# A change to a kernel

A Trainium2 kernel in raw Bass. Each change is traced through the code before it is run; then its result is given, and at the end why.

## The inputs

From the reference program:

~~~python
D_MODEL = 1024
BATCH = 1
SEQ = 1024
DEPTH = 1
D_MIX = 2 * D_MODEL
D_SSM = D_MIX // 2
SSM_HEAD_DIM = 64
SSM_HEADS = D_SSM // SSM_HEAD_DIM
SSM_GROUPS = 2
SSM_HEADS_PER_GROUP = SSM_HEADS // SSM_GROUPS
D_STATE = 128
D_CONV = 5
CHUNK = 128
D_XBC = D_SSM + 2 * SSM_GROUPS * D_STATE
D_ATTN = D_MIX - D_SSM
ATTN_HEADS = 8
ATTN_HEAD_DIM = D_ATTN // ATTN_HEADS // 2
ATTN_V_DIM = 2 * ATTN_HEAD_DIM
Q_BLOCK = 128
D_IN_PROJ = D_SSM + D_XBC + 2 * SSM_HEADS + 4 * D_ATTN
ALPHA = (2.0 * DEPTH) ** 0.25
BETA = (8.0 * DEPTH) ** -0.25
LN_EPS = 1e-5
RMS_EPS = 1e-5
_first_inputs = first_inputs
_narrow_inputs = first_inputs
CHUNK_2 = 64
D_MIX_2 = D_MODEL
HEAD_DIM = 64
GROUP_W = D_MIX_2 // 4
A_GROUPS = GROUP_W // HEAD_DIM
A_BLOCK = 128
B_HEADS = GROUP_W // HEAD_DIM
B_PREV_CHUNKS = 8
B_BAND = (B_PREV_CHUNKS + 1) * CHUNK_2
REL_CLIP = 128
C_HEADS = GROUP_W // HEAD_DIM
IDX_HEADS = 8
IDX_DIM = 64
TOPK_MAX = 256
T5_BUCKETS = 32
T5_MAX_DIST = 128
N_MEM = 256
def setup_inputs(seed=0):
    out = dict(first_inputs(seed))
    for name, value in second_inputs(seed + 1).items():
        if name != "x":
            out[name + "_2"] = value
    for name, value in third_inputs(seed + 2).items():
        if name != "x":
            out[name + "_3"] = value
    return out
def setup_inputs(seed=0):
    import zlib
    import numpy as np
    out = dict(_drawn_inputs(seed))
    spreads = {}
    factors = {'sinks_3': 2.82, 'norm_mlp_g_3': 2.714}
    for name, (base, spread) in spreads.items():
        noise = np.random.default_rng([zlib.crc32(name.encode()), seed]).standard_normal(out[name].shape)
        drawn = base * np.exp(spread * noise) if base else spread * noise
        out[name] = __import__('jax').numpy.asarray(drawn.astype(out[name].dtype))
    for name, factor in factors.items():
        out[name] = (out[name] * factor).astype(out[name].dtype)
    return out
~~~

## The kernel

This version passes the check below. Parts that the changes do not touch are left out, as marked.

~~~python
import math
from contextlib import ExitStack
import concourse.bass as bass
from concourse import mybir
P = 128
D = 1024
S = 1024
ST = S // P
KT = D // P
F32 = mybir.dt.float32
F32R = mybir.dt.float32r
ALU = mybir.AluOpType
# ... lines 13 to 58 left out
TAKEN_OVER = {
# ... lines 60 to 66 left out
    "wn_sc": ("conv_silu", 12), "wn_shift": ("conv_turned", 10), "wn_exp": ("conv_out", 10), "wn_turned": ("sc_tri", 16),
    "wn_copied": ("sc_exp", 16), "wn_av": ("sc_M", 16), "wn_y": ("sc_y", 16), "wn_ms": ("sc_yadd", 16), "wn_root": ("sc_yn", 8),
    "wn_z": ("sc_ms", 8), "wn_den": ("sc_rms", 8), "wn_sink": ("qk_hi", 32), "wn_sunk": ("qk_lo", 32),
# ... lines 70 to 76 left out
    def at(self, name, n):
        return self[name], n + (TAKEN_OVER[name][1] if name in TAKEN_OVER else 0)
# ... lines 79 to 85 left out
    def __init__(self, S, name, lanes, order=()):
        self.sems, self.values, self.n = [S[f"{name}{i}"] for i in range(lanes)], [0] * lanes, 0
        self.order = list(order)
        self.at = {x: (self.sems[i % lanes], 16 * (i // lanes + 1)) for i, x in enumerate(self.order)}
# ... lines 90 to 97 left out
        self.at[name] = (self.sems[lane], self.values[lane])
# ... lines 99 to 102 left out
        self.nc, self.prefix, self.at, self.end = nc, prefix, start, end
# ... lines 104 to 130 left out
def natural(pe, out, xT, st, w, c0, n, more=()):
# ... lines 132 to 157 left out
def norm_scale(K, v, s, out, src, g, b):
    K.vs.mark(v.reciprocal(s[:, 14:15], s[:, 14:15]))
    K.vs.mark(v.scalar_tensor_tensor(out, src, s[:, 12:13], g, ALU.subtract, ALU.mult))
# ... lines 161 to 166 left out
def square_scale(K, v, s, out, src, g):
    K.vs.mark(v.reciprocal(s[:, 1:2], s[:, 1:2]))
# ... lines 169 to 179 left out
    sp, S, L, dr, m = K.sp, K.S, K.loads, K.dr, K.p1
# ... lines 181 to 195 left out
    for st in range(1, 5):
# ... lines 197 to 211 left out
    a, S, m = K.a, K.S, K.p1
# ... lines 213 to 216 left out
def split_lo(K, item):
    v, S, m = K.v, K.S, K.p1
    v.wait_ge(S["nw_hi"], item + 1)
    v.tensor_tensor(m.wlo[item % 4], m.stage[item % 2], m.whi[item % 4], ALU.subtract).then_inc(S["nw_lo"], 1)
def dve_norm(K):
    v, S, m = K.v, K.S, K.p1
# ... lines 223 to 225 left out
    def front(st):
        v.wait_ge(*K.loads[("x", st)])
        norm_stats(K, v, K.stat[st], m.x[st % 3]).then_inc(S["ln_var"], 1)
    def turned_lo(st):
        v.wait_ge(S["ln_hi"], st + 1)
        cols = slice(st * P, (st + 1) * P)
        v.tensor_tensor(K.hTlo[:, :, cols], by_k(K.pair[3]), K.hThi[:, :, cols], ALU.subtract).then_inc(S["ln_lo"], 1)
# ... lines 233 to 240 left out
    def normed(st):
# ... lines 242 to 247 left out
        s, h = K.stat[st], m.h[st % 3]
        K.vs.mark(v.scalar_tensor_tensor(h, m.x[st % 3], s[:, 12:13], m.ln_g, ALU.subtract, ALU.mult))
# ... lines 250 to 258 left out
    for st in range(1, ST):
# ... lines 260 to 266 left out
        w, st = n // ST, n % ST
        if st in (2, 4) and w + 1 < len(NAT) and 2 * (w + 1) + (st == 4) >= 4:
# ... lines 269 to 272 left out
    a, S, m = K.a, K.S, K.p1
# ... lines 274 to 280 left out
    for st in range(ST):
# ... lines 282 to 285 left out
        if st in (4, 5):
# ... lines 287 to 290 left out
        w, st = n // ST, n % ST
# ... lines 292 to 297 left out
    pe, S, m = K.pe, K.S, K.p1
    pe.wait_ge(*K.loads["eye"])
    def job(n, part):
        w, st = n // ST, n % ST
# ... lines 302 to 331 left out
def pool_norm(K):
    g, S, m = K.g, K.S, K.p1
# ... lines 334 to 340 left out
    for st in range(ST):
        g.wait_ge(S["ln_var"], st + 1)
        s = K.stat[st][:, 14:15]
# ... lines 344 to 356 left out
    for st in range(ST - 3, ST):
# ... lines 358 to 379 left out
def dve_item(K, n):
# ... lines 381 to 383 left out
    K.v.tensor_tensor(K.it_lo[n % 2], K.it_stage[n % 2], K.it_hi[n % 2], ALU.subtract).then_inc(K.S["it_lo"], 1)
# ... lines 385 to 395 left out
    sp, S, L, dr, m = K.sp, K.S, K.loads, K.dr, K.p2
# ... lines 397 to 414 left out
    pe, S, m = K.pe, K.S, K.p2
# ... lines 416 to 458 left out
def act_conv(K):
    a, S, m = K.a, K.S, K.p2
# ... lines 461 to 469 left out
    for r in range(14):
# ... lines 471 to 498 left out
        if r == 2:
# ... lines 500 to 502 left out
            a.activation(u, u, ACT.Exp, scale=-1.0).then_inc(S["dt_u"], 1)
            a.wait_ge(*K.loads["A_log0"])
            a.wait_ge(*K.loads["A_log1"])
            a.activation(K.A32, K.A32, ACT.Exp).then_inc(S["A_exp"], 1)
        if r == 8:
            a.wait_ge(S["cum_sub"], 1)
            a.activation(K.carry, K.bank[7][:, 0:256].rearrange("p (s n) -> p s n", s=ST), ACT.Exp).then_inc(S["steps"], 1)
            a.activation(K.to_end, K.to_end, ACT.Exp).then_inc(S["steps"], 1)
            a.activation(K.from_start, K.cum, ACT.Exp).then_inc(S["steps"], 1)
def dve_conv(K):
    v, S, vs, m = K.v, K.S, K.vs, K.p2
    def then(instruction):
        vs.mark(instruction)
        v.wait_ge(vs.sem, vs.n)
# ... lines 517 to 526 left out
    def time_steps():
        v.wait_ge(S["dt_u"], 1)
        then(v.tensor_scalar(z, u, 2.0, None, ALU.add))
        then(v.reciprocal(z, z))
        then(v.tensor_tensor(z, z, u, ALU.mult))
        then(v.tensor_tensor(z2, z, z, ALU.mult))
        then(v.tensor_scalar(dt, z2, 1.0 / 19, 1.0 / 17, ALU.mult, ALU.add))
        for n in range(15, 0, -2):
            then(v.tensor_tensor(dt, dt, z2, ALU.mult))
            then(v.tensor_scalar(dt, dt, 1.0 / n, None, ALU.add))
            if n in (13, 7, 3):
                yield
        then(v.tensor_tensor(dt, dt, z, ALU.mult))
        then(v.tensor_scalar(V, V, 0.0, None, ALU.max))
        then(v.scalar_tensor_tensor(dt, dt, 2.0, V, ALU.mult, ALU.add))
        v.wait_ge(S["A_exp"], 1)
        then(v.tensor_scalar(K.A32, K.A32, -1.0, None, ALU.mult))
# ... lines 544 to 547 left out
    for r in range(12):
        tile = CONV_TILES[r]
        if r == 8:
            v.wait_ge(S["cum_mm"], 1)
            sums = K.bank[6][:, 0:256].rearrange("p (d s h) -> p s d h", d=2, s=ST)
            then(v.tensor_copy(K.cum.rearrange("p s (d h) -> p s d h", d=2), sums))
            v.tensor_tensor(K.to_end, K.bank[7][:, 0:256].rearrange("p (s n) -> p s n", s=ST), K.cum, ALU.subtract).then_inc(S["cum_sub"], 1)
# ... lines 555 to 561 left out
        for j in range(TAPS):
            tap = K.convw[:, tile, j:j + 1]
            if j == 0:
                then(v.tensor_scalar(acc, raw[:, 0:S_LEN], tap, None, ALU.mult))
            elif j < TAPS - 1:
                then(v.scalar_tensor_tensor(acc, raw[:, j:j + S_LEN], tap, acc, ALU.mult, ALU.add))
# ... lines 568 to 584 left out
    g, S, m = K.g, K.S, K.p2
# ... lines 586 to 603 left out
        at = []
# ... lines 605 to 613 left out
    pe, S = K.pe, K.S
# ... lines 615 to 626 left out
    a, S, qk = K.a, K.S, K.p3.qk
# ... lines 628 to 636 left out
def dve_quarters(K, ks):
    v, S = K.v, K.S
    for k in ks:
        x = k // 2
        if k % 2:
# ... lines 642 to 645 left out
            if k // 4 % 2 == 0:
                v.scalar_tensor_tensor(lo, K.bank[x % 2], HD ** -0.5, hi, ALU.mult, ALU.subtract).then_inc(S["qk_lo"], 1)
            else:
                v.tensor_tensor(lo, K.bank[x % 2], hi, ALU.subtract).then_inc(S["qk_lo"], 1)
# ... lines 650 to 652 left out
    sp, S, L, m = K.sp, K.S, K.loads, K.p3
# ... lines 654 to 701 left out
    pe, S, m = K.pe, K.S, K.p3
# ... lines 703 to 708 left out
    pe, S, m = K.pe, K.S, K.p3
# ... lines 710 to 794 left out
def act_scan(K):
    a, S, m = K.a, K.S, K.p3
# ... lines 797 to 805 left out
    def exps(c, gr):
# ... lines 807 to 810 left out
        a.activation(m.E.rearrange("p h l -> p (h l)"), K.pair[1], ACT.Exp).then_inc(S["sc_exp"], 1)
    def diagonal(c):
        a.wait_ge(S["sc_rms"], c + 1)
        for gr in range(GROUPS):
            last = a.activation(m.diag[gr], K.eye, ACT.Copy, scale=K.stat[c][:, 2 + gr:3 + gr])
# ... lines 816 to 824 left out
    a.activation(K.lam[:, 0:2], K.lam[:, 0:2], ACT.Exp).then_inc(S["lam_exp"], 1)
# ... lines 826 to 850 left out
def pool_scan(K):
    g, S, m = K.g, K.S, K.p3
# ... lines 853 to 889 left out
    for c in range(ST + 1):
        if c < ST - 1:
            scaled(ST + c)
        if c:
            s = K.stat[c - 1][:, 2:4]
# ... lines 895 to 904 left out
    v, S, lq = K.v, K.S, K.p4.lq
# ... lines 906 to 909 left out
def lambda_sum(K):
    v, lam = K.v, K.lam
    v.wait_ge(K.S["lam_exp"], 1)
    K.vs.mark(v.tensor_tensor(lam[:, 2:3], lam[:, 1:2], lam[:, 0:1], ALU.subtract))
    v.wait_ge(K.vs.sem, K.vs.n)
    K.vs.mark(v.tensor_scalar(lam[:, 2:3], lam[:, 2:3], -LAM_INIT, None, ALU.add))
def dve_scan(K):
    v, S, vs, m = K.v, K.S, K.vs, K.p3
    conv_over(K, v)
    def then(instruction):
        vs.mark(instruction)
        v.wait_ge(vs.sem, vs.n)
# ... lines 922 to 926 left out
    def faded(use, ch, d):
        v.wait_ge(S["sc_m"], K.misc_order.index(use) + 1)
        then(v.tensor_tensor(flat(m.state), flat(m.state), per_head(K.carry, ch, d), ALU.mult))
# ... lines 930 to 958 left out
    def gated(c):
        y, s = m.y[c % 2], K.stat[c]
        v.wait_ge(S["sc_yadd"], 2 * c + 2)
        v.wait_ge(*K.loads[("zg", c)])
        then(v.tensor_tensor(y, y, m.zg, ALU.mult))
# ... lines 964 to 969 left out
    vs.mark(v.tensor_tensor(K.below, K.lower, K.eye, ALU.subtract))
    vs.mark(v.tensor_tensor(K.above, K.upper, K.eye, ALU.subtract))
    v.wait_ge(S["dtA_hi"], 1)
    v.wait_ge(vs.sem, vs.n)
    v.tensor_tensor(K.dtA_lo, K.dtA, K.dtA_hi, ALU.subtract).then_inc(S["dtA_lo"], 1)
# ... lines 975 to 997 left out
    for c in range(ST + 1):
# ... lines 999 to 1011 left out
        if c < ST:
# ... lines 1013 to 1017 left out
            if c:
                v.wait_ge(S["sc_misc"], K.misc_order.index(("off", c)) + 1)
                then(v.tensor_tensor(m.y[c % 2], m.y[c % 2], m.yb, ALU.add))
# ... lines 1021 to 1033 left out
    S = K.S
# ... lines 1035 to 1044 left out
    sp, S, L, dr, m = K.sp, K.S, K.loads, K.dr, K.p4
# ... lines 1046 to 1078 left out
    pe, S, m = K.pe, K.S, K.p4
# ... lines 1080 to 1131 left out
def act_att(K):
    a, S, m = K.a, K.S, K.p4
    for r in range(UNITS + 6):
        u = r - 4
        if 0 <= u < UNITS:
# ... lines 1137 to 1139 left out
            a.activation(m.junk, K.bank[u % 2][:, 0:P], ACT.Square, accum_out=K.stat[u % 12][:, 7:8]).then_inc(S["att_sq"], 1)
# ... lines 1141 to 1146 left out
        for i, mp in enumerate((m.map0[r % 3], m.map1[r % 2])):
            if r < UNITS:
                s = K.stat[r % 12]
                a.wait_ge(S["att_shift"], 2 * r + i + 1)
                a.activation(mp, mp, ACT.Exp, bias=s[:, i:i + 1], scale=-1.0, accum_out=s[:, 2 + i:3 + i]).then_inc(S["att_exp"], 1)
# ... lines 1152 to 1160 left out
def dve_att(K):
    v, S, vs, m = K.v, K.S, K.vs, K.p4
    def then(instruction):
        vs.mark(instruction)
        v.wait_ge(vs.sem, vs.n)
    for r in range(UNITS + 6):
        if r < UNITS:
            h, t = r // ST, r % ST
            if t == 0:
# ... lines 1170 to 1173 left out
                then(v.tensor_scalar(m.dist, m.dist, 0.5 if h else -0.5, None, ALU.mult))
            x0 = S_LEN - P - t * P
            s = K.stat[r % 12]
# ... lines 1177 to 1184 left out
        if 0 <= u < UNITS:
            s = K.stat[u % 12]
# ... lines 1187 to 1189 left out
        if 0 <= u < UNITS:
            s, m0, m1 = K.stat[u % 12], m.map0[u % 3], m.map1[u % 2]
            v.wait_ge(S["att_exp"], 2 * u + 2)
            vs.mark(v.reciprocal(s[:, 4:5], s[:, 3:4]))
            then(v.tensor_scalar(s[:, 6:7], s[:, 2:3], s[:, 2:3], LN_EPS, ALU.mult, ALU.mult))
            then(v.scalar_tensor_tensor(s[:, 5:6], s[:, 4:5], s[:, 2:3], K.lam[:, 2:3], ALU.mult, ALU.mult))
            v.scalar_tensor_tensor(m0, m1, s[:, 5:6], m0, ALU.mult, ALU.add).then_inc(S["att_mix"], 1)
        u = r - 4
        if 0 <= u < UNITS:
# ... lines 1199 to 1206 left out
            v.scalar_tensor_tensor(m.out[u % 2], K.bank[u % 2][:, 0:P], K.stat[u % 12][:, 8:9], gate_place(K, h)[:, t], ALU.mult, ALU.mult).then_inc(S["att_y"], 1)
        if 0 <= r - GROUP_ROUND - 2 < 6:
            dve_group_step(K, *divmod(r - GROUP_ROUND - 2, 3))
def pool_att(K):
    g, S, m = K.g, K.S, K.p4
    for u in range(UNITS + 1):
        if u < UNITS:
            s = K.stat[u % 12][:, 8:9]
# ... lines 1215 to 1224 left out
    S = K.S
# ... lines 1226 to 1232 left out
    sp, S, L, m = K.sp, K.S, K.loads, K.p5
# ... lines 1234 to 1241 left out
        for st in range(4 * sh, 4 * sh + 4):
# ... lines 1243 to 1249 left out
    a, S, m = K.a, K.S, K.p5
# ... lines 1251 to 1273 left out
def dve_group_step(K, g, step):
    v, S, m = K.v, K.S, K.p5
    if step == 2:
        v.wait_ge(S["og_hi"], 2 * g + 2)
        v.tensor_tensor(m.ylo[g % 2], m.ystage[g % 2], m.yhi[g % 2], ALU.subtract).then_inc(S["og_lo"], 1)
# ... lines 1279 to 1285 left out
    if g % 8 < 4:
        last = v.scalar_tensor_tensor(out, src, K.gssm[:, i:i + 1], hi, ALU.mult, ALU.subtract)
    else:
        last = v.tensor_tensor(out, src, hi, ALU.subtract)
# ... lines 1290 to 1292 left out
    sp, S, L, m = K.sp, K.S, K.loads, K.p5
# ... lines 1294 to 1304 left out
    for st in range(4, ST):
# ... lines 1306 to 1312 left out
    pe, S, m = K.pe, K.S, K.p5
# ... lines 1314 to 1328 left out
    pe, S, m = K.pe, K.S, K.p5
# ... lines 1330 to 1370 left out
    a, S, m = K.a, K.S, K.p5
# ... lines 1372 to 1391 left out
def pool_out1(K):
    g, S, m = K.g, K.S, K.p5
    att_over(K, g)
    for st in range(ST):
        for i in range(2):
            g.wait_ge(S[("pj_var", "pj_var2")[i]], st + 1)
            s = K.stat[(2 * st + i) % 12][:, 14:15]
# ... lines 1399 to 1401 left out
def dve_out1(K):
    v, S, vs, m = K.v, K.S, K.vs, K.p5
# ... lines 1404 to 1408 left out
    def first(st):
        r, s = m.r[st % 4], K.stat[(2 * st) % 12]
# ... lines 1411 to 1415 left out
        vs.mark(v.scalar_tensor_tensor(r, r, s[:, 12:13], m.g, ALU.subtract, ALU.mult))
# ... lines 1417 to 1419 left out
    def second(st):
        r, s, h2 = m.r[st % 4], K.stat[(2 * st + 1) % 12], m.h2[st % 4]
# ... lines 1422 to 1426 left out
        vs.mark(v.scalar_tensor_tensor(h2, r, s[:, 12:13], m.g2, ALU.subtract, ALU.mult))
# ... lines 1428 to 1430 left out
    def low(st):
        cols = slice(st * P, (st + 1) * P)
        v.wait_ge(S["pj_hT"], st + 1)
        v.tensor_tensor(K.h2lo[:, :, cols], by_k(turn_pair(K, st)), K.h2hi[:, :, cols], ALU.subtract).then_inc(S["pj_hlo"], 1)
# ... lines 1435 to 1441 left out
        for norm, st in NORMS1.get(g, ()):
# ... lines 1443 to 1480 left out
    for st in range(4, ST):
# ... lines 1482 to 1491 left out
    a, S, o = K.a, K.S, K.project["b2p"]
# ... lines 1493 to 1503 left out
def dve_part_y(K, q, out):
    v, S = K.v, K.S
    src, hi, lo = part_y(K, q, out)
    v.wait_ge(*S.at("py_hi", 2 * q + out + 1))
    v.tensor_tensor(lo, src, hi, ALU.subtract).then_inc(S["py_lo"], 1)
def act_part_w(K, c):
    a, S, o = K.a, K.S, K.project["b2p"]
# ... lines 1511 to 1515 left out
def dve_part_w(K, c):
    v, S, o = K.v, K.S, K.project["b2p"]
    ks = slice(K_ORDER[2 * c], K_ORDER[2 * c] + 2)
    for half in range(2):
        v.wait_ge(*S.at("pw_hi", 2 * (c - VECTOR_W) + half + 1))
        v.tensor_tensor(o.wlo[half][:, ks], o.w[half][:, ks], o.whi[half][:, ks], ALU.subtract).then_inc(S["pw_lo"], 1)
def dve_both_w(K, c):
    v, S, vs, o = K.v, K.S, K.vs, K.project["b2p"]
# ... lines 1524 to 1529 left out
    for half in range(2):
        v.wait_ge(vs.sem, vs.n - 1 + half)
        v.tensor_tensor(o.wlo[half][:, ks], o.w[half][:, ks], o.whi[half][:, ks], ALU.subtract).then_inc(S["pw_lo"], 1)
# ... lines 1533 to 1541 left out
    sp, S, L, o = K.sp, K.S, K.loads, K.project[p]
# ... lines 1543 to 1548 left out
    for st in range(ST):
# ... lines 1550 to 1556 left out
    pe, S, o = K.pe, K.S, K.project[p]
# ... lines 1558 to 1582 left out
        st = r - 2
# ... lines 1584 to 1594 left out
def dve_project(K, p):
    v, S, vs, o = K.v, K.S, K.vs, K.project[p]
# ... lines 1597 to 1599 left out
    for r in range(ST + 1):
# ... lines 1601 to 1603 left out
        st = r - 1
        if st >= 0:
            x, s = o.r[st % 3], K.stat[(2 * st) % 12]
# ... lines 1607 to 1613 left out
            h2, s = o.h2[st % 2], K.stat[(2 * st + 1) % 12]
# ... lines 1615 to 1642 left out
def act_project(K, p):
    a, S, o = K.a, K.S, K.project[p]
# ... lines 1645 to 1647 left out
    for r in range(ST + 2):
# ... lines 1649 to 1651 left out
        st = r - 2
# ... lines 1653 to 1655 left out
        st = r - 1
        if 0 <= st < ST:
            a.wait_ge(S["pj_var"], o.n0 + st + 1)
            root(a, K.stat[(2 * st) % 12][:, 14:15]).then_inc(S["pj_std"], 1)
            a.wait_ge(S["pj_var2"], o.n0 + st + 1)
            s = K.stat[(2 * st + 1) % 12]
            root(a, s[:, 14:15] if o.b2 is not None else s[:, 1:2]).then_inc(S["pj_std2"], 1)
def pool_project(K, p):
    g, S, o = K.g, K.S, K.project[p]
    for st in range(ST):
# ... lines 1666 to 1672 left out
    for st in range(4, ST):
# ... lines 1674 to 1684 left out
    sp, S, L, dr, m = K.sp, K.S, K.loads, K.dr, K.p1
# ... lines 1686 to 1691 left out
    pe, S = K.pe, K.S
# ... lines 1693 to 1701 left out
    a, S = K.a, K.S
# ... lines 1703 to 1706 left out
    sp, S, L = K.sp, K.S, K.loads
# ... lines 1708 to 1716 left out
    sp, S, L, m = K.sp, K.S, K.loads, K.p2
# ... lines 1718 to 1720 left out
    pe, S, m = K.pe, K.S, K.p2
# ... lines 1722 to 1736 left out
    a, S, m = K.a, K.S, K.p2
# ... lines 1738 to 1743 left out
def dve_memory(K):
    v, S, m = K.v, K.S, K.p2
    v.wait_ge(S["mem_hi"], 1)
    v.tensor_tensor(m.mk[1], K.bank[6], m.mk[0], ALU.subtract).then_inc(S["mem_lo"], 1)
def sp_memory_out(K):
    sp, S, L, m = K.sp, K.S, K.loads, K.p2
# ... lines 1750 to 1788 left out
        for at, event in list(due):
# ... lines 1790 to 1854 left out
def dve_item2(K, n):
# ... lines 1856 to 1860 left out
    v.tensor_tensor(lo, K.t2.stage[:, :, 0:m], hi, ALU.subtract).then_inc(K.S["w2_lo"], 1)
def pool_item2(K, n):
# ... lines 1863 to 1866 left out
    g.tensor_tensor(lo, m.stage[:, :, 0:w], hi, ALU.subtract).then_inc(K.S["w2_lo"], 1)
# ... lines 1868 to 1873 left out
    at, out = 0, {}
# ... lines 1875 to 1883 left out
    pe, S, m = K.pe, K.S, K.t2
# ... lines 1885 to 1904 left out
    a, S = K.a, K.S
# ... lines 1906 to 1921 left out
    a.activation(row2(K, n, 0, kind in PARTED)[0:w, ss], bank[0:w], func, bias=bias, scale=scale).then_inc(S["p1_act"], 1)
    for item in SPLIT_AFTER.get(x, ()):
        act_item2(K, item)
def dve_half(K, x):
    v, S = K.v, K.S
# ... lines 1927 to 1932 left out
    v.scalar_tensor_tensor(row2(K, n, 1, True)[0:w, ss], K.bank[x % 2][0:w], K.bcol[0:w, n:n + 1], row2(K, n, 0, True)[0:w, ss], ALU.add, ALU.subtract).then_inc(S["p1_dve"], 1)
def pool_low(K, n):
    g, S = K.g, K.S
    i = LOW_BY_POOL.index(n)
    g.wait_ge(S["p1_act"], HALF_AT[(n, 1)] + 1)
    g.tensor_tensor(row2(K, n, 1, True), row2(K, n, 1, False), row2(K, n, 0, True), ALU.subtract).then_inc(S["row_lo"], 1)
    g.wait_ge(S["row_lo"], i + 1)
def quarter_behind_levels():
    at = PLAN2.index(LEVELS2[-1])
# ... lines 1942 to 1945 left out
    sp, S, L, dr, m = K.sp, K.S, K.loads, K.dr, K.t2
# ... lines 1947 to 1968 left out
    pe, S, m = K.pe, K.S, K.t2
# ... lines 1970 to 2014 left out
    a, S, m = K.a, K.S, K.t2
# ... lines 2016 to 2047 left out
def sgu_norm(K):
    v, S, vs, m = K.v, K.S, K.vs, K.t2
    v.wait_ge(S["p1_read"], misc2(K, ("t", "v", 1)) + 1)
    for st in range(ST):
# ... lines 2052 to 2061 left out
    for st in range(ST):
        vs.mark(v.scalar_tensor_tensor(m.vn[:, st], m.vn[:, st], m.stats[:, st, 6:7], m.g, ALU.subtract, ALU.mult))
# ... lines 2064 to 2069 left out
        self.K, self.at, self.held, self.turn = K, {}, {}, 0
# ... lines 2071 to 2075 left out
        self.at[i] = self.K.vs.n
# ... lines 2077 to 2095 left out
        K = self.K
# ... lines 2097 to 2110 left out
        K = self.K
# ... lines 2112 to 2127 left out
        K = self.K
# ... lines 2129 to 2135 left out
        K = self.K
        v, S = K.v, K.S
# ... lines 2138 to 2148 left out
        K = self.K
        v, S = K.v, K.S
# ... lines 2151 to 2162 left out
        K = self.K
        v, S, vs = K.v, K.S, K.vs
# ... lines 2165 to 2201 left out
        K = self.K
        v, S, k, x = K.v, K.S, K.kth[i], K.sel[t]
# ... lines 2204 to 2235 left out
    v, S, vs, m = K.v, K.S, K.vs, K.t2
# ... lines 2237 to 2294 left out
    g, S, m = K.g, K.S, K.t2
# ... lines 2296 to 2310 left out
    g, S, m = K.g, K.S, K.t2
# ... lines 2312 to 2360 left out
def attention_queries(K, A, heads=range(4)):
# ... lines 2362 to 2367 left out
def attention_keys(K, A, heads=range(4)):
# ... lines 2369 to 2401 left out
    sp, S, L = K.sp, K.S, K.loads
# ... lines 2403 to 2421 left out
def row_sums(K, T):
    return K.stat[T % 12][:, 4:8]
def row_ones(K, T):
    return K.stat[T % 12][:, 8:12]
def pe_attend(K):
    pe, S, C = K.pe, K.S, K.attend
# ... lines 2428 to 2478 left out
def act_attend(K):
    a, S, C = K.a, K.S, K.attend
    for r in range(ALL_UNITS + 3):
# ... lines 2482 to 2489 left out
        if u < ALL_UNITS:
            a.wait_ge(S["at_shift"], u + 1)
            e, s = C.maps[u % 4][:, 0:C.widths[u]], K.stat[u % 12]
            a.activation(e, e, ACT.Exp, bias=s[:, 0:1], scale=-1.0, accum_out=row_sums(K, u // 4)[:, u % 4:u % 4 + 1]).then_inc(S["at_exp"], 1)
        if r == ALL_UNITS:
            act_part_y(K, 0, False)
def dve_attend(K, top):
    v, S, vs, C = K.v, K.S, K.vs, K.attend
# ... lines 2498 to 2503 left out
    for r in range(ALL_UNITS + 7):
# ... lines 2505 to 2516 left out
        if u < ALL_UNITS:
            A, h, t = stage_of(K, u)
            width = C.widths[u]
            e, s = C.maps[u % 4][:, 0:width], K.stat[u % 12]
# ... lines 2521 to 2560 left out
    g, S, C = K.g, K.S, K.attend
# ... lines 2562 to 2589 left out
    at, before, out = 0, {}, []
# ... lines 2591 to 2604 left out
NH, NKV, W2 = 8, 2, 512
# ... lines 2606 to 2608 left out
    v, S, vs, m = K.v, K.S, K.vs, K.m3
# ... lines 2610 to 2628 left out
def sp_gate(K):
    sp, S, L, dr, m = K.sp, K.S, K.loads, K.dr, K.m3
# ... lines 2631 to 2636 left out
    for h in range(10):
        L.start(sp, ("gqk", h), m.gqk[:, h], rows(dr["q_norm_g_3" if h < NH else "k_norm_g_3"][0]))
    L.start(sp, "sinks", m.neg_sink, rows(dr["sinks_3"][0]))
# ... lines 2640 to 2652 left out
    pe, S, m = K.pe, K.S, K.m3
# ... lines 2654 to 2673 left out
    a, S, m = K.a, K.S, K.m3
# ... lines 2675 to 2688 left out
def pool_gate(K):
    g, S, m = K.g, K.S, K.m3
# ... lines 2691 to 2693 left out
    for h in range(NH):
# ... lines 2695 to 2699 left out
def dve_gate(K, taps):
    v, S, vs, m = K.v, K.S, K.vs, K.m3
# ... lines 2702 to 2717 left out
    v.tensor_scalar(m.gqk[:, 0:NH], m.gqk[:, 0:NH], HD ** -0.5, None, ALU.mult).then_inc(S["g3_small"], 1)
    v.wait_ge(*K.loads["sinks"])
    v.tensor_scalar(m.neg_sink, m.neg_sink, -1.0, None, ALU.mult).then_inc(S["g3_small"], 1)
    v.wait_ge(*K.loads["win"])
    for h in range(NH):
        v.wait_ge(*K.stores[("win_in", h)])
    v.tensor_tensor(m.bias, m.bias, over(m.win, 1, NH), ALU.add).then_inc(S["g3_small"], 1)
def pe_qkv3(K):
    pe, S, m = K.pe, K.S, K.m3
# ... lines 2727 to 2729 left out
        st = r - 2
# ... lines 2731 to 2746 left out
def act_qkv3(K):
    a, S, m = K.a, K.S, K.m3
    a.wait_ge(S["q3_edge"], 2)
    for r in range(ST + 2):
        st = r - 2
# ... lines 2752 to 2758 left out
        if r < ST:
            pair, s = K.pair[r % 2], K.stat[r]
# ... lines 2761 to 2770 left out
def dve_qkv3(K, taps):
    v, S, vs, m = K.v, K.S, K.vs, K.m3
    def then(instruction):
        vs.mark(instruction)
        v.wait_ge(vs.sem, vs.n)
    v.wait_ge(S["g3_small"], 1)
    for st in range(ST):
        raw, sq, s = m.raw[st % 2], m.sq[st % 3], K.stat[st]
        v.wait_ge(S["q3_sq"], st + 1)
        then(v.tensor_reduce(s[:, 0:10], by_head(sq), mybir.AxisListType.X, ALU.add))
        v.tensor_scalar(s[:, 0:10], s[:, 0:10], RMS3_EPS, None, ALU.add).then_inc(S["q3_ms"], 1)
        v.wait_ge(S["q3_root"], st + 1)
        then(v.reciprocal(s[:, 0:10], s[:, 0:10]))
        v.wait_ge(S["q3_raw"], st + 1)
        then(v.tensor_tensor(by_head(raw), by_head(raw), over(s[:, 0:10], 2, HD), ALU.mult))
        vs.mark(v.tensor_tensor(sq[:, 0:512].rearrange("p (i a e) -> p a i e", a=NKV, e=HD), raw[:, 0:512].rearrange("p (a i e) -> p a i e", a=NKV, e=HD),
                                m.gqk[:, 0:NH].rearrange("p (a i) e -> p a i e", a=NKV), ALU.mult))
        v.tensor_tensor(by_head(sq[:, 512:640]), by_head(raw)[:, NH:10], m.gqk[:, NH:10], ALU.mult).then_inc(S["q3_scaled"], 1)
        some(taps, (6, 6, 6, 6, 6, 5, 3, 0)[st])
def window(u):
    st = u // NH
    n = 2 if st else 1
    return u % NH, st, n, st + 1 - n
def turn_number(u):
    return u + ((u - 5) // 8 if u >= 5 else 0)
def mix_number(st):
    return min(8 * st + 13, ST * NH) + st
# ... lines 2798 to 2802 left out
    pe, S, m, n = K.pe, K.S, K.m3, mix_number(st)
# ... lines 2804 to 2806 left out
def pe_window(K):
    pe, S, m = K.pe, K.S, K.m3
    N = ST * NH
    pe.wait_ge(S["q3_out"], ST)
    for r in range(N + 5):
        u = r - 9
        if u >= 0 and u % NH == NH - 1:
            pe_mix(K, u // NH)
        i = norm3_tile(r, 0)
        if i is not None:
            if i == 0:
                pe.wait_ge(S["taps"], 4)
            else:
                pe.wait_ge(*S.at("n3_copied", i))
            transposed(pe, K.bank[3], [m.acc[k][:, i * P:(i + 1) * P] for k in range(4)], K.eye).then_inc(S["n3_turned"], 1)
        u = r - 5
        if 0 <= u < N:
            h, st, n, t0 = window(u)
            if h == 0 and st >= 2:
                pe.wait_ge(*S.at("wn_y", st - 1))
            pe.wait_ge(*S.at("wn_copied", turn_number(u) + 1))
            products(pe, K.bank[4 + st % 2][:, h * HD:(h + 1) * HD],
                     [(m.turned[u % 4][:, k], m.vv[:, t0 + k, (h // 4) * HD:(h // 4 + 1) * HD]) for k in range(n)]).then_inc(S["wn_av"], 1)
        u = r - 3
        if 0 <= u < N:
            h, st, n, t0 = window(u)
            bank = turn_number(u)
            if bank >= 2:
                pe.wait_ge(*S.at("wn_copied", bank - 1))
            pe.wait_ge(*S.at("wn_exp", u + 1))
            transposed(pe, K.bank[6 + bank % 2], [m.maps[u % 4][:, k * P:(k + 1) * P] for k in range(n)], K.eye).then_inc(S["wn_turned"], 1)
        u = r
        if u < N:
            h, st, n, t0 = window(u)
            if u >= 3:
                pe.wait_ge(*S.at("wn_shift", u - 2))
            pe.matmul(K.bank[u % 3][:, 0:n * P], m.qT[:, h % 4, h // 4, st * P:(st + 1) * P], m.kT[:, t0 * P:(st + 1) * P], start=True, stop=True).then_inc(S["wn_sc"], 1)
def act_mix(K, st):
    a, S, m, n = K.a, K.S, K.m3, mix_number(st)
    a.wait_ge(*S.at("wn_turned", n + 1))
    a.activation(m.mixT[:, 0:HV, st * P:(st + 1) * P], by_k(K.bank[6 + n % 2]), ACT.Copy).then_inc(S["wn_copied"], 1)
def out_weights(K, r, engine):
    c, rest = divmod(r, 7)
    if rest or not 0 <= c < 8:
        return None
    if c % 4 == 0:
        engine.wait_ge(*K.loads[f"w_out3_{c // 4}"])
    return c, c // 4, slice(c % 4 * 2, c % 4 * 2 + 2)
def act_out_weights(K, r):
    place = out_weights(K, r, K.a)
    if place:
        c, half, ks = place
        if c == 0:
            K.a.wait_ge(K.S["q3_mm"], ST)
        K.a.activation(K.m4.whi[half][:, ks], K.slot[1 + half][:, ks], ACT.Copy).then_inc(K.S["o3_whi"], 1)
def dve_out_weights(K, r):
    place = out_weights(K, r, K.v)
    if place:
        c, half, ks = place
        K.v.wait_ge(*K.S.at("o3_whi", c + 1))
        K.v.tensor_tensor(K.m4.wlo[half][:, ks], K.slot[1 + half][:, ks], K.m4.whi[half][:, ks], ALU.subtract).then_inc(K.S["o3_wlo"], 1)
def act_parts(K, st):
    m, mixT = K.m4, K.m3.mixT
    K.a.activation(m.mhi[st % 2][:, 0:HV], mixT[:, 0:HV, st * P:(st + 1) * P], ACT.Copy).then_inc(K.S["n3_mix"], 1)
def mix_lo(K, st):
    return K.m4.lo[:, :, st * P:(st + 1) * P] if st else K.m4.lo0
def dve_parts(K, st):
    m, mixT = K.m4, K.m3.mixT
    K.v.wait_ge(*K.S.at("n3_mix", 2 * st + 1))
    K.v.tensor_tensor(mix_lo(K, st)[:, 0:HV], mixT[:, 0:HV, st * P:(st + 1) * P], m.mhi[st % 2][:, 0:HV], ALU.subtract).then_inc(K.S["n3_mlo"], 1)
def act_window(K):
    a, S, m = K.a, K.S, K.m3
    N = ST * NH
    for r in range(N + 3):
        u = r - 9
        if u >= 0 and u % NH == NH - 1:
            act_mix(K, u // NH)
        u = r - 3
        if 0 <= u < N:
            n = turn_number(u)
            if u >= 4:
                a.wait_ge(*S.at("wn_av", u - 3))
            a.wait_ge(*S.at("wn_turned", n + 1))
            w = window(u)[2]
            a.activation(m.turned[u % 4][:, 0:w], by_k(K.bank[6 + n % 2][:, 0:w * P]), ACT.Copy).then_inc(S["wn_copied"], 1)
        u = r
        if u < N:
            h, st, n, _ = window(u)
# ... lines 2895 to 2903 stand in the diff
            a.activation(K.m3n.y[:, i], K.bank[3], ACT.Copy).then_inc(S["n3_copied"], 1)
        act_out_weights(K, r - 3)
        if r == NORM3 + 41:
            a.wait_ge(*S.at("n3_y", ST))
            act_parts(K, 0)
def power(K, x):
    return K.g.tensor_tensor(x, x, K.half.to_broadcast([P, x.shape[1]]), ALU.pow)
def pool_window(K):
    g, S = K.g, K.S
    for r in range(ST * NH):
        u = r - 6
        if u >= 0 and u % NH == NH - 1:
            st = u // NH
            g.wait_ge(*S.at("wn_ms", st + 1))
            power(K, K.stat[(2 * st + 1) % 12][:, 1:2]).then_inc(S["wn_root"], 1)
        i = norm3_tile(r, 3)
        if i is not None:
            g.wait_ge(*S.at("n3_ms", i + 1))
            power(K, K.m3n.rs0[:, i:i + 1]).then_inc(S["n3_root"], 1)
def window_scaled(K, st):
    v, S, m = K.v, K.S, K.m3
    y, z = m.ys[(2 * st) % 3], m.ys[(2 * st + 1) % 3]
    v.wait_ge(*S.at("wn_root", st + 1))
    v.scalar_tensor_tensor(z, y, K.stat[(2 * st + 1) % 12][:, 1:2], m.ga, ALU.mult, ALU.mult).then_inc(S["wn_z"], 1)
def window_row(K, st):
    v, S, m = K.v, K.S, K.m3
    s, s2, y, z = K.stat[(2 * st) % 12], K.stat[(2 * st + 1) % 12], m.ys[(2 * st) % 3], m.ys[(2 * st + 1) % 3]
    v.wait_ge(*S.at("wn_av", NH * (st + 1)))
    if st >= 2:
        v.wait_ge(*S.at("wn_turned", mix_number(st - 2) + 1))
    v.wait_ge(*S.at("wn_den", st + 1))
    v.tensor_tensor(by_head(y), by_head(K.bank[4 + st % 2]), over(s[:, 0:NH], 2, HD), ALU.mult).then_inc(S["wn_y"], 1)
    v.wait_ge(*S.at("wn_y", st + 1))
    square_stats(K, v, s2, z, y, RMS3_EPS).then_inc(S["wn_ms"], 1)
def dve_window(K, taps):
    v, S, vs, m, c = K.v, K.S, K.vs, K.m3, K.m3n
    N = ST * NH
    def then(instruction):
        vs.mark(instruction)
        v.wait_ge(vs.sem, vs.n)
    v.wait_ge(S["g3_small"], 3)
    v.wait_ge(*K.loads["attn_g"])
    for r in range(N + 1):
        u = r - 6
        if u >= 0 and u % NH == NH - 1:
            window_row(K, u // NH)
        u = r
        if u < N:
            h, st, n, _ = window(u)
            s = K.stat[(2 * st) % 12]
            v.wait_ge(*S.at("wn_sc", u + 1))
            if u >= 4:
# ... lines 2956 to 2967 stand in the diff
        some(taps, 1)
        dve_out_weights(K, r - 4)
        i = norm3_tile(r, 2)
        if i is not None:
            v.wait_ge(*S.at("n3_copied", i + 1))
            then(v.bn_stats(c.stats[:, i], c.y[:, i]))
            then(v.bn_aggr(c.mv[:, i], c.stats[:, i]))
            v.tensor_scalar(c.rs0[:, i:i + 1], c.mv[:, i, 1:2], RMS3_EPS, None, ALU.add).then_inc(S["n3_ms"], 1)
        i = norm3_tile(r, 3)
        if i is not None:
            if i == 0:
                for name in ("conv_ln_g_3", "conv_ln_b_3"):
                    v.wait_ge(*K.loads[name])
            v.wait_ge(*S.at("n3_root", i + 1))
            then(v.scalar_tensor_tensor(c.y[:, i], c.y[:, i], c.mv[:, i, 0:1], c.gl, ALU.subtract, ALU.mult))
            v.scalar_tensor_tensor(c.y[:, i], c.y[:, i], c.rs0[:, i:i + 1], c.bl, ALU.mult, ALU.add).then_inc(S["n3_y"], 1)
        if r == NORM3 + 42:
            v.wait_ge(*S.at("n3_turned", ST))
            dve_parts(K, 0)
def sp_out3(K):
    sp, S, L, n, m = K.sp, K.S, K.loads, K.m3n, K.m4
    sp.wait_ge(S["taps"], 4)
    L.start(sp, "conv_ln_g_3", n.gl, rows(K.dr["conv_ln_g_3"][0]))
    L.start(sp, "conv_ln_b_3", n.bl, rows(K.dr["conv_ln_b_3"][0]))
    sp.wait_ge(*S.at("n3_turned", ST))
    L.start(sp, "conv_out_g_3", n.gout, rows(K.dr["conv_out_g_3"][0]))
    L.start(sp, "gm", m.gm, rows(K.dr["norm_mlp_g_3"][0]))
    sp.wait_ge(*S.at("wn_copied", ST * NH + ST))
    for st in range(ST):
        L.start(sp, ("x3", st), m.x3[:, st], K.x3_dram[st * P:(st + 1) * P, :])
    sp.wait_ge(*S.at("n3_z", ST))
    L.start(sp, ("mlp", 0), item_tiles(mlp_place(K, 0)[0], 0), item_source(K, 0))
    sp.wait_ge(*S.at("o3_mm", ST))
    L.start(sp, ("mlp", 1), item_tiles(mlp_place(K, 1)[0], 1), item_source(K, 1))
def pe_out3(K):
    pe, S, n, m = K.pe, K.S, K.m3n, K.m4
    def turned(st):
        if st < 2:
            pe.wait_ge(*S.at("wn_copied", ST * NH + ST - 1 + st))
        else:
            pe.wait_ge(*S.at("n3_mlo", 2 * (st - 2) + 2))
        pe.wait_ge(*S.at("n3_z", st + 1))
        transposed(pe, K.bank[6 + st % 2], [n.z[st % 3][:, k * P:(k + 1) * P] for k in range(HV)], K.eye).then_inc(S["n3_turned"], 1)
    def part(r, conv):
        hi, lo, first = m.mhi[r % 2], mix_lo(K, r), HV if conv else 0
        pe.wait_ge(*S.at("n3_mlo", 2 * r + conv + 1))
        for half in range(2):
            for k in range(first, first + HV):
                for i, (x, w) in enumerate(((hi, m.whi), (hi, m.wlo), (lo, m.whi))):
                    last = pe.matmul(K.pair[r % 2][:, half * 512:(half + 1) * 512], x[:, k], w[half][:, k], start=k + i == 0, stop=k + i == KT + 1)
        return last
    pe.wait_ge(*S.at("o3_wlo", 8))
    part(0, 0)
    turned(0)
    pe_mix(K, ST - 1)
    for r in range(ST):
        if r >= 2:
            pe.wait_ge(*S.at("o3_x", r - 1))
        elif r == 1:
            pe.wait_ge(*S.at("n3_copied", ST))
        if r:
            part(r, 0)
        part(r, 1).then_inc(S["o3_mm"], 1)
        if r + 1 < ST:
            turned(r + 1)
        if r:
            row_turned(K, r - 1)
def row_turned(K, st):
    pe, S, m = K.pe, K.S, K.m4
    if st:
        pe.wait_ge(*S.at("o3_lo", st))
    pe.wait_ge(*S.at("o3_h", st + 1))
    transposed(pe, K.pair[2], [m.h[st % 2][:, k * P:(k + 1) * P] for k in range(KT)], K.eye).then_inc(S["o3_turned"], 1)
def act_out3(K):
    a, S, n, m = K.a, K.S, K.m3n, K.m4
    def silu(st):
        a.wait_ge(*S.at("n3_y", st + 1))
        a.activation(n.y[:, st], n.y[:, st], ACT.Silu).then_inc(S["n3_silu"], 1)
    def mixed(st):
        a.wait_ge(*S.at("n3_turned", ST + st + 1))
        a.activation(m.mhi[st % 2][:, HV:KT], by_k(K.bank[6 + st % 2]), ACT.Copy).then_inc(S["n3_mix"], 1)
    for st in range(3):
# ... lines 3050 to 3052 left out
    for st in range(3, ST):
# ... lines 3054 to 3062 left out
        st = r - 1
# ... lines 3064 to 3066 left out
def pool_out3(K):
    g, S, n = K.g, K.S, K.m3n
    for st in range(3):
        g.wait_ge(*S.at("n3_ms", ST + st + 1))
        power(K, n.rs[:, st:st + 1]).then_inc(S["n3_root"], 1)
        if st == 0:
            g.wait_ge(*S.at("wn_ms", ST))
            power(K, K.stat[(2 * ST - 1) % 12][:, 1:2]).then_inc(S["wn_root"], 1)
    for r in range(ST):
# ... lines 3076 to 3079 left out
        power(K, K.stat[r][:, 1:2]).then_inc(S["o3_root"], 1)
def dve_out3(K):
    v, S, vs, n, m = K.v, K.S, K.vs, K.m3n, K.m4
    def then(instruction):
        vs.mark(instruction)
        v.wait_ge(vs.sem, vs.n)
    def squares(st):
# ... lines 3087 to 3091 left out
        then(v.tensor_tensor_reduce(n.z[st % 3], n.y[:, st], n.y[:, st], 1.0 / W2, 0.0, ALU.mult, ALU.add, n.rs[:, st:st + 1]))
        v.tensor_scalar(n.rs[:, st:st + 1], n.rs[:, st:st + 1], RMS3_EPS, None, ALU.add).then_inc(S["n3_ms"], 1)
    def mixed(st):
# ... lines 3095 to 3097 left out
        v.tensor_tensor(mix_lo(K, st)[:, HV:KT], by_k(K.bank[6 + st % 2]), m.mhi[st % 2][:, HV:KT], ALU.subtract).then_inc(S["n3_mlo"], 1)
# ... lines 3099 to 3114 left out
    for r in range(ST + 1):
# ... lines 3116 to 3124 left out
        st = r
        if st < ST:
            h, s = m.h[st % 2], K.stat[st]
# ... lines 3128 to 3135 left out
        st = r - 1
        if st >= 0:
            v.wait_ge(*S.at("o3_hi", st + 1))
            cols = slice(st * P, (st + 1) * P)
            v.tensor_tensor(m.lo[:, :, cols], by_k(K.pair[2]), m.hi[:, :, cols], ALU.subtract).then_inc(S["o3_lo"], 1)
# ... lines 3141 to 3166 left out
    sp, S, L, m = K.sp, K.S, K.loads, K.m5
# ... lines 3168 to 3174 left out
    pe, S, m = K.pe, K.S, K.m5
# ... lines 3176 to 3211 left out
def weights_split(K, n, hi, lo):
    e, S = (K.a if hi else K.v), K.S
# ... lines 3214 to 3224 left out
    if lo:
        e.wait_ge(*S.at("ml_whi", n + 1))
        e.tensor_tensor(low, stage, high, ALU.subtract).then_inc(S["ml_wlo"], 1)
def act_mlp(K):
    a, S, m = K.a, K.S, K.m5
# ... lines 3230 to 3247 left out
def dve_mlp(K):
    v, S, m = K.v, K.S, K.m5
    v.wait_ge(*S.at("o3_lo", ST))
    for n, (kind, fb) in enumerate(ITEMS):
        if kind == "up":
            for f in range(FB):
# ... lines 3254 to 3258 left out
                v.tensor_tensor(m.act[fb % 3][1][:, f], tmp, m.act[fb % 3][0][:, f], ALU.subtract).then_inc(S["ml_alo"], 1)
# ... lines 3260 to 3271 left out
    for st in range(ST):
        K.g.wait_ge(*K.S.at("ml_acc", ST * (BLOCKS - 1) + st + 1))
        K.stores.start(K.g, ("out", st), K.out[0, st * P:(st + 1) * P, :], K.m4.x3[:, st])
    for st in range(ST):
# ... lines 3276 to 3281 left out
    K.h_dram, K.xs_dram, K.yb_dram = dram("h_spill", (S_LEN, D)), dram("x_spill", (ST, P, D)), dram("y_backward", (ST, P, D))
    K.nat_dram = {w: dram(f"{w}_spill", (ST, P, D)) for w in "zvg"}
    K.qk_dram, K.yT_dram = dram("qk_spill", (2 * A_HEADS, 2, P, S_LEN)), dram("yT_spill", (2 * KT, P, S_LEN))
    top = Space(nc, "b1", K.slots0, TOP)
    K.hThi, K.hTlo = top.take("hThi", [P, KT, S_LEN], F32R), top.take("hTlo", [P, KT, S_LEN], F32R)
    narrow0 = top.at
    a, m = Space(nc, "b1ln", narrow0, TOP), Part()
    K.p1 = m
# ... lines 3290 to 3297 left out
    K.row_dram = {name: dram(f"{name}_row", (n, length)) for name, n, length in ROW_KINDS}
    K.wide_dram = {name: dram(f"{name}_wide", (n, P, length)) for name, n, length in ROW_KINDS}
# ... lines 3300 to 3446 left out
def block_three_memory(nc, K):
# ... lines 3448 to 3459 left out
    m.neg_sink, m.bias, m.ga = a.take("sink", [P, NH]), a.take("bias", [P, NH, WIN]), a.take("ga", [P, W2])
# ... lines 3461 to 3465 left out
    m.hot, m.tab = a.take("hot", [32, WIN_LEN]), a.take("tab", [32, NH])
    K.win_dram = [nc.dram_tensor(f"win{h}", (P, WIN_LEN), F32).ap() for h in range(NH)]
# ... lines 3468 to 3500 left out
def store_order():
# ... lines 3502 to 3509 left out
    for h in range(NH):
# ... lines 3511 to 3581 left out
def program(nc, dram, out):
    with ExitStack() as ctx:
# ... lines 3584 to 3595 left out
        K.half, K.minus, K.stat, K.lam = fixed.take("half", [P, 1]), fixed.take("minus", [P, 1]), fixed.several("stat", 12, [P, 24]), fixed.take("lam", [P, 4])
# ... lines 3597 to 3636 left out
~~~

## The check

Each version is built for the chip and then run in the instruction-level simulator with its race detector on. The run must end, and the outputs must be finite and agree with the reference within bounds. A version can fail by a data race, a semaphore race, a deadlock, NaN or inf, wrong values, a read of memory that it has not written, or a refusal by the build. The simulator fills memory that was never written with NaN and refuses most reads of bytes that still belong to an earlier tile.

## Change 1, to the kernel above

~~~diff
--- before.py
+++ after.py
@@ -2895,9 +2895,11 @@
             s, e = K.stat[(2 * st) % 12], m.maps[u % 4][:, 0:n * P]
             a.wait_ge(*S.at("wn_shift", u + 1))
             a.activation(e, e, ACT.Exp, bias=s[:, h:h + 1], scale=-1.0, accum_out=s[:, 8 + h:9 + h]).then_inc(S["wn_exp"], 1)
-            if h == NH - 1:
-                a.wait_ge(*S.at("wn_sink", st + 1))
-                a.activation(s[:, 0:NH], s[:, 0:NH], ACT.Exp).then_inc(S["wn_sunk"], 1)
+        u = r - 1
+        if 0 <= u < N and u % NH == NH - 1:
+            s = K.stat[2 * (u // NH) % 12]
+            a.wait_ge(*S.at("wn_sink", u // NH + 1))
+            a.activation(s[:, 0:NH], s[:, 0:NH], ACT.Exp).then_inc(S["wn_sunk"], 1)
         i = norm3_tile(r, 1)
         if i is not None:
             a.wait_ge(*S.at("n3_turned", i + 1))
@@ -2956,12 +2958,17 @@
                 v.wait_ge(*S.at("wn_turned", turn_number(u - 4) + 1))
             v.tensor_tensor_reduce(m.maps[u % 4][:, 0:n * P], K.bank[u % 3][:, 0:n * P], m.bias[:, h, WIN - n * P:WIN], -1.0, m.neg_sink[:, h:h + 1],
                                    ALU.add, ALU.min, s[:, h:h + 1]).then_inc(S["wn_shift"], 1)
-            if h == NH - 1:
-                v.wait_ge(*S.at("wn_exp", u + 1))
-                v.tensor_tensor(s[:, 0:NH], s[:, 0:NH], m.neg_sink, ALU.subtract).then_inc(S["wn_sink"], 1)
-                v.wait_ge(*S.at("wn_sunk", st + 1))
-                then(v.tensor_tensor(s[:, 0:NH], s[:, 0:NH], s[:, 8:16], ALU.add))
-                v.reciprocal(s[:, 0:NH], s[:, 0:NH]).then_inc(S["wn_den"], 1)
+        u = r - 1
+        if 0 <= u < N and u % NH == NH - 1:
+            s = K.stat[2 * (u // NH) % 12]
+            v.wait_ge(*S.at("wn_exp", u + 1))
+            v.tensor_tensor(s[:, 0:NH], s[:, 0:NH], m.neg_sink, ALU.subtract).then_inc(S["wn_sink"], 1)
+        u = r - 2
+        if 0 <= u < N and u % NH == NH - 1:
+            s = K.stat[2 * (u // NH) % 12]
+            v.wait_ge(*S.at("wn_sunk", u // NH + 1))
+            then(v.tensor_tensor(s[:, 0:NH], s[:, 0:NH], s[:, 8:16], ALU.add))
+            v.reciprocal(s[:, 0:NH], s[:, 0:NH]).then_inc(S["wn_den"], 1)
         u = r - 6
         if u >= 0 and u % NH == NH - 1:
             window_scaled(K, u // NH)
~~~

### Trace

1. The diff, hunk by hunk.
 - `act_window`: the pair "wait `wn_sink`, `Exp` on `s[:, 0:NH]`, increment `wn_sunk`" leaves the `if h == NH - 1` branch and runs under `u = r - 1`, one trip later. `s` becomes `K.stat[2 * (u // NH) % 12]`.
 - `dve_window`, first half: "wait `wn_exp`, subtract `m.neg_sink`, increment `wn_sink`" moves to `u = r - 1`.
 - `dve_window`, second half: "wait `wn_sunk`, add `s[:, 8:16]`, reciprocal, increment `wn_den`" moves to `u = r - 2`.
 - Touched: stat tiles columns 0 to 15 (and `m.neg_sink`, read), semaphores `wn_exp`, `wn_sink`, `wn_sunk`, `wn_den` and, through `then`, `vs.sem`. No bank, shape or allocation changes.

2. Is the new index the same tile? `2 * (u // NH) % 12` parses as `(2 * (u // NH)) % 12`. The old form is `(2 * st) % 12` with `st = u // NH`. For u = 7 both give 0, for u = 15 both give 2, for u = 63 both give 14 % 12 = 2. The tile is the same. `K.stat` tiles are `[P, 24]`, so `s[:, 8:16]` is inside. The operands are those of the earlier instructions, SBUF fp32, on the same engines. Closed.

3. Does rebinding `u` and `s` in the loop disturb later code? In `act_window` the following code takes `norm3_tile(r, 1)` and `r - 3`, with no use of `u` or `s`. In `dve_window` the next line is `u = r - 6`, followed by `window_scaled(K, u // NH)`, and the rest uses `r`. Closed.

4. First row, engine by engine. Does the delayed exchange make a cycle in the middle of the loop?
 - ACT r = 7: waits `wn_shift` 8, exponentiates u = 7, `wn_exp` reaches 8.
 - DVE r = 8: reduces u = 8 (`wn_shift` 9), then waits `wn_exp` 8. ACT gave it at r = 7 and needed only `wn_shift` 8, from DVE r = 7. `wn_sink` becomes 1.
 - ACT r = 8: waits `wn_shift` 9, which DVE r = 8 issues before its `wn_exp` wait, then waits `wn_sink` 1. `wn_sunk` becomes 1.
 - DVE r = 9: waits `wn_sc` 10 and `wn_turned` for u = 5, `turn_number(5) + 1` = 6. PE's score for u = 9 needs `wn_shift` 7, already present; the turn of u = 5 comes at PE r = 8 and needs `wn_exp` 6 and an earlier copy. Nothing there needs `wn_den`.
 - DVE r = 9 then waits `wn_sunk` 1, adds, waits its own mark, takes the reciprocal: `wn_den` 1.
 No cycle arises here.

5. Could the delay let another instruction touch the same stat columns? During r = 8 and 9 the new units belong to row 1 and write `K.stat[2]`; row 0 uses `K.stat[0]`. The subtraction waits for all eight exponentials, which read `s[:, h:h + 1]` as bias and write `s[:, 8 + h:9 + h]`. ACT's row exponential waits for `wn_sink`, and DVE's sum waits for `wn_sunk`. The Trainium skill's VectorE page warns that a same-engine read after write is unsafe without a semaphore; `then(...)` puts one between the sum and the reciprocal. Tile 0 comes back at row 6, u = 48, long after `window_row(K, 0)`. Closed by these waits.

6. Is `wn_den` ready for its consumer in middle rows? `window_row` for row 3 runs at r = 31 + 6 = 37 and waits `wn_den` 4. The increment comes at r = 31 + 2 = 33, ahead of it in DVE's program. `wn_den` is incremented at r = 9, 17, 25, 33, 41, 49 and 57 for rows 0 to 6. Middle rows close.

7. Last row, ACT. `for r in range(N + 3)` with N = `ST * NH` = 64 runs r = 0 to 66. `u = r - 1` = 63 at r = 64, inside. ACT waits `wn_sink` 8 there.

8. Last row, DVE. `for r in range(N + 1)` runs r = 0 to 64.
 - `u = r - 1` reaches 63 at r = 64: `wn_exp` 64 comes from ACT r = 63, and `wn_sink` becomes 8. ACT's r = 64 exponential can finish and `wn_sunk` becomes 8.
 - `u = r - 2` reaches 62 at r = 64. 62 % 8 = 6, so the branch is not taken. u = 63 would need r = 65, which the loop does not have.
 So the sum and reciprocal of row 7 are never emitted. The loop header is printed and the diff does not alter it. `wn_den` gets 7 increments; before the change it got 8, the last at r = 63.

9. Does anything wait for the eighth? `window_row(K, 7)` holds `v.wait_ge(*S.at("wn_den", st + 1))`, count 8. `TAKEN_OVER` maps `wn_den` to `("sc_rms", 8)`, so `at` gives 16 while the value ends at 15. Within `dve_window`, `window_row` gets u = 7 to 55 (r = 61 for 55), so row 7 must be done after it. Its call site is in left-out lines, presumably of `dve_out3`. The need is visible elsewhere: `pool_out3` executes `g.wait_ge(*S.at("wn_ms", ST))`, and the only printed producer of `wn_ms` is the tail of `window_row`. If `window_row(K, 7)` is called, DVE stops at `wn_den` 16 ahead of its increment; if it were not called, Pool would stop at that `wn_ms` wait. Either way the wait is never met.

10. Could a left-out line supply the missing increment? The earlier version already supplied all eight in `dve_window` at h = 7 of every row, and the left-out lines are unchanged. One more producer would have put `wn_den` one above the row count in the passing version. The physical semaphore's earlier user `sc_rms` ends at its offset of 8. No printed line other than `wn_den`'s own reciprocal adds to it after that.

11. How far does the stall spread? DVE stuck in row 7 gives no `wn_y` or `wn_ms` for row 7; Pool halts in `pool_out3` on `wn_ms` after its first `n3_root`, and `wn_root` for row 7 is not given. `window_scaled(K, 7)` cannot produce `wn_z`. The later row products that rely on the row-7 mix, and the output stores behind `ml_acc`, cannot complete. No wrong number can be compared, since the run does not reach its end.

12. Weighing. The moved accesses are ordered and rows 0 to 6 work. Row 7 loses its `wn_den` increment because `u = r - 2` overruns `range(N + 1)` by one trip. The loss is certain on every schedule, and no race was found ahead of it. The forecast is a hang at the DVE wait for the eighth `wn_den`.

Verdict before the run: it deadlocks (chance of passing: 3 in 100).

### Result

The version deadlocked.

~~~text
DeadlockException: Deadlock detected!
simulate(): machine quiescent with 41 timeline(s) still parked — deadlock:
  core 0 I-14705: parked on SemWait { wait: SyncWait { sync_type: semaphore, id: 154, ant_name: Some("conv_raw"), wait_mode: sem_ge_imm, wait_value: Some(13), wait_reg: None }, receive_overhead_ns: 29 }
  core 0 I-1739: parked on SemWait { wait: SyncWait { sync_type: semaphore, id: 153, ant_name: Some("sc_exp"), wait_mode: sem_ge_imm, wait_value: Some(88), wait_reg: None }, receive_overhead_ns: 0 }
  core 0 I-22082: parked on SemWait { wait: SyncWait { sync_type: semaphore, id: 121, ant_name: Some("nat_mm"), wait_mode: sem_ge_imm, wait_value: Some(57), wait_reg: None }, receive_overhead_ns: 8 }
[cut]
~~~

## Trying a fix

Steps 8 and 9 found this fault. The cut message fits: I-1739 waits for `sc_exp` 88, which is `wn_copied` 72 plus 16, the last copy behind row 7's mix. The repair can give `dve_window` trip 65; one more trip keeps the staggering for every row.

~~~diff
--- before.py
+++ after.py
@@ -2946,5 +2946,5 @@
     v.wait_ge(S["g3_small"], 3)
     v.wait_ge(*K.loads["attn_g"])
-    for r in range(N + 1):
+    for r in range(N + 2):
         u = r - 6
         if u >= 0 and u % NH == NH - 1:
~~~

Trip 65 waits for `wn_sunk` 8, which ACT gives at r = 64, and raises `wn_den` to 8. On that trip `u = r - 6` is 59 and `dve_out_weights` gets 61, so neither does anything. The left-out `norm3_tile` and `some` likely do nothing so late either; the ACT loop already calls `norm3_tile` up to r = 66. A hidden second fault is a small risk, so a pass is likely. Chance of passing: 93 in 100.

The patched version passed the check.

The pass confirms that the missing trip alone caused the failure; the patched version was not run on a chip. The patch cures the fault and gives up nothing of the change: it issues row 7's sum and reciprocal on trip 65. Emitting those two after the loop would be another place to mend. That `norm3_tile` and `some` are idle on that trip was a guess at left-out lines; the run shows only that the call is harmless.

## Why change 1 failed

The deciding rule comes from the code: with unit u starting on trip u, work delayed by k trips needs at least N + k trips, unless code after the loop issues what is left. Before the change the sum and reciprocal stood at u = 63 itself, inside N + 1 trips. A chip would hang too (not run): the Trainium skill's page on hangs lists an unsatisfiable semaphore wait as a cause.

The trace in hindsight. The forecast was right, by the real cause; step 8 decided it. Step 4 has one false phrase: ACT r = 7 "needed only `wn_shift` 8". ACT's program at r = 7 first waits `wn_av` 1 and `wn_turned` 5 for u = 4. PE supplies those by its r = 7 from `wn_shift` values up to 5, so the conclusion of no cycle stands. Steps 9 and 11 rested on the left-out call of `window_row` for row 7 and on the unseen order in `dve_out3`.

To carry over. When work in a software-pipelined loop is moved to `u = r - k`, check on each engine that the loop runs to the last unit plus k or that code after it issues the remaining work, and count the final semaphore increments against their last wait.
